# A change to a kernel

A Trainium2 kernel in raw Bass. Each change is traced through the code before it is run; then its result is given, and at the end why.

## The inputs

From the reference program:

~~~python
D_MODEL = 1024
BATCH = 1
SEQ = 512
DEPTH = 2
GRID_W = 64
CTX_LEN = 256
HEAD_DIM = 64
NORM_EPS = 1e-6
ROPE_BASE = 10000.0
POOL_WIDTH = 512
POOL_GROUPS = 4
POOL_WINDOWS = (2, 4, 8, 16)
POOL_GROUP_W = POOL_WIDTH // POOL_GROUPS
NA_HEADS = 8
NA_KH = 8
NA_KW = 16
NA_QC = 16
NA_KC = 32
SWA_HEADS = 8
SWA_KV_HEADS = 2
SWA_WINDOW = 128
SWA_BLOCK = 128
PEER_HEADS = 8
PEER_NKEYS = 128
PEER_EXPERTS = PEER_NKEYS * PEER_NKEYS
PEER_DKEY = 256
PEER_TOPK = 16
PEER_CHUNK = 128
NA_WIDTH = NA_HEADS * HEAD_DIM
SWA_Q_WIDTH = SWA_HEADS * HEAD_DIM
SWA_KV_WIDTH = SWA_KV_HEADS * HEAD_DIM
OFF_KN = 0
OFF_VN = OFF_KN + NA_WIDTH
OFF_KW = OFF_VN + NA_WIDTH
OFF_VW = OFF_KW + SWA_KV_WIDTH
CTX_KV_COLS = OFF_VW + SWA_KV_WIDTH
OFF_QN = CTX_KV_COLS
OFF_QW = OFF_QN + NA_WIDTH
OFF_A = OFF_QW + SWA_Q_WIDTH
OFF_G = OFF_A + POOL_WIDTH
IN_COLS = OFF_G + 3 * D_MODEL
kernel_name = 'hybrid_pool_natten_swa_peer_dit'
_drawn_inputs = setup_inputs
def setup_inputs(seed: int = 0) -> dict:
    key = jax.random.key(seed)
    ks = jax.random.split(key, 24)
    f32 = jnp.float32
    nrm = lambda k, shape, s: jax.random.normal(k, shape, f32) * s
    return {
        'x': nrm(ks[0], (BATCH, SEQ, D_MODEL), 1.0),
        'c': nrm(ks[1], (BATCH, D_MODEL), 1.0),
        'ctx': nrm(ks[2], (BATCH, CTX_LEN, D_MODEL), 1.0),
        'c_ctx': nrm(ks[3], (D_MODEL,), 1.0),
        'ada_w': nrm(ks[4], (DEPTH, D_MODEL, 6 * D_MODEL), D_MODEL ** -0.5),
        'ada_b': nrm(ks[5], (DEPTH, 6 * D_MODEL), 0.02),
        'norm1_g': 1.0 + nrm(ks[6], (DEPTH, D_MODEL), 0.02),
        'norm2_g': 1.0 + nrm(ks[7], (DEPTH, D_MODEL), 0.02),
        'w_in': nrm(ks[8], (DEPTH, D_MODEL, IN_COLS), D_MODEL ** -0.5),
        'pool_w': nrm(ks[9], (DEPTH, POOL_GROUPS, POOL_GROUP_W, POOL_GROUP_W), POOL_GROUP_W ** -0.5),
        'pool_scale': 1.0 + nrm(ks[10], (DEPTH, POOL_WIDTH), 0.1),
        'na_rpb': nrm(ks[11], (DEPTH, NA_HEADS, 2 * NA_KH - 1, 2 * NA_KW - 1), 0.1),
        'swa_sink': nrm(ks[12], (DEPTH, SWA_HEADS), 0.5),
        'w_branch_a': nrm(ks[13], (DEPTH, POOL_WIDTH, D_MODEL), POOL_WIDTH ** -0.5),
        'w_branch_b': nrm(ks[14], (DEPTH, NA_WIDTH, D_MODEL), NA_WIDTH ** -0.5),
        'w_branch_c': nrm(ks[15], (DEPTH, SWA_Q_WIDTH, D_MODEL), SWA_Q_WIDTH ** -0.5),
        'w_out': nrm(ks[16], (DEPTH, D_MODEL, D_MODEL), D_MODEL ** -0.5),
        'peer_wq': nrm(ks[17], (DEPTH, D_MODEL, PEER_HEADS * PEER_DKEY), D_MODEL ** -0.5),
        'peer_keys': nrm(ks[18], (DEPTH, PEER_HEADS, 2, PEER_NKEYS, PEER_DKEY // 2), (PEER_DKEY // 2) ** -0.5),
        'peer_u': nrm(ks[19], (DEPTH, PEER_EXPERTS, D_MODEL), D_MODEL ** -0.5),
        'peer_v': nrm(ks[20], (DEPTH, PEER_EXPERTS, D_MODEL), 0.5),
        'final_g': 1.0 + nrm(ks[21], (D_MODEL,), 0.02),
    }
def setup_inputs(seed=0):
    import zlib
    import numpy as np
    out = dict(_drawn_inputs(seed))
    spreads = {}
    factors = {'swa_sink': 8.0, 'final_g': 7.55, 'na_rpb': 2.688}
    for name, (base, spread) in spreads.items():
        noise = np.random.default_rng([zlib.crc32(name.encode()), seed]).standard_normal(out[name].shape)
        drawn = base * np.exp(spread * noise) if base else spread * noise
        out[name] = __import__('jax').numpy.asarray(drawn.astype(out[name].dtype))
    for name, factor in factors.items():
        out[name] = (out[name] * factor).astype(out[name].dtype)
    return out
~~~

## The kernel

This version passes the check below. Parts that the changes do not touch are left out, as marked.

~~~python
from contextlib import ExitStack, contextmanager
import concourse.bass as bass
from concourse import mybir
F32 = mybir.dt.float32
U32 = mybir.dt.uint32
ALU = mybir.AluOpType
ACT = mybir.ActivationFunctionType
AX = mybir.AxisListType
P = 128
D = 1024
KB = D // P
DEPTH = 2
SEQ, CTX = 512, 256
TOK = SEQ + CTX
LT, CT = SEQ // P, CTX // P
NT = LT + CT
GRID_W, QC, KC = 64, 16, 32
ROWS = SEQ // GRID_W
NCB = GRID_W // QC
HD = 64
PAIRS = 4
TW = 48
MODS = 6 * D
MCH = MODS // 512
AR = 4
POOLS = (2, 4, 8, 16)
PADL = 8
PADW = PADL + SEQ + PADL + PADL + CTX + PADL
HEADS, TOPK, NKEYS = 8, 16, 128
RING = 8
ITS = HEADS
SCALE = HD ** -0.5
EPS = 1e-6
LOW = -3.0e38
MASKED = -1.0e30
DB = KB // 2
def live_tiles(l):
    return NT if l < DEPTH - 1 else LT
def token_groups(l):
    return [(0, SEQ), (SEQ, CTX)] if l < DEPTH - 1 else [(0, SEQ)]
def key_start(n):
    return min(max(n * QC - 8, 0), GRID_W - KC)
class Steps:
    def __init__(self, eng, sem):
        self.eng, self.sem, self.n, self.at = eng, sem, 0, 0
    def done(self, instruction, held=None):
        instruction.then_inc(self.sem, 1)
        self.n += 1
        self.eng.wait_ge(self.sem, self.at + self.n)
        if held:
            self.eng.sem_inc(held, 1)
    @contextmanager
    def loop(self, count, per):
        first, outer = self.n, self.at
        with self.eng.Fori(0, count) as i:
            self.at = outer + i * per
            yield i
            assert self.n - first == per, f"the loop takes {self.n - first} steps"
        self.at = outer
        self.n = first + count * per
def build(nc, t):
    with ExitStack() as ctx:
        sb = lambda name, shape, dt=F32: ctx.enter_context(nc.sbuf_tensor(name, shape, dt))
        sem = lambda name: ctx.enter_context(nc.semaphore(name))
        per_layer = lambda name: [sem(f"{name}{l}") for l in range(DEPTH)]
        X = sb("X", [P, NT, D])
        H = sb("H", [P, NT, D])
        arena = sb("arena", [P, 33280])
# ... lines 69 to 81 left out
        PS = ctx.enter_context(nc.psum_tensor("PS", [P, 8, 512], F32))
        PSF = PS[:].rearrange("p b n -> p (b n)")
        def view(at, *dims):
            n = 1
            for d in dims:
                n *= d
            v = arena[:, at:at + n]
            if len(dims) == 2:
                return v.rearrange("p (a b) -> p a b", b=dims[1])
            if len(dims) == 3:
                return v.rearrange("p (a b c) -> p a b c", b=dims[1], c=dims[2])
            return v
        hT = view(27136, KB, TOK)
        qwT = view(0, PAIRS, TOK)
        kwT = view(3072, 2, TOK)
        Vw = view(4608, NT, P)
        VN = view(5376, 10, 512)
        oT = [view(10496 + 3072 * b, PAIRS, TOK) for b in range(3)]
        w_tok = view(10496, 10240)
        vn_st = view(20736, 2, 512)
        kdup = view(21760, 2, 2 * P)
        q_rot = view(22272, 2, 512)
        r_tmp = view(23296, 512)
        k_rot = view(23808, P)
        wqk = view(19712, 2, KB, P)
        k_st = view(21760, TOK)
        q_st = view(22528, TOK)
        prob = view(23296, 2, 640)
        probT = view(24576, 2, 5 * P)
        v_st = view(25856, 10, P)
        vw_st = view(5376, NT, P)
        q_2nd = view(26112, TOK)
        rpbT = H[:].rearrange("p a b -> p (a b)")[:, 0:8 * ROWS * TW].rearrange(
            "p (h r w) -> p h r w", h=8, r=ROWS)
# ... lines 116 to 132 left out
        U = view(12544, RING, D)
        V = view(12544 + RING * D, RING, D)
# ... lines 135 to 178 left out
        s_wqk = sem("s_wqk")
        a_z, a_zc, a_sk = sem("a_z"), sem("a_zc"), sem("a_sk")
        a_s, a_nm, a_p, a_n, a_t, a_pt, a_v, a_o, a_oc = [
            sem(x) for x in ("a_s", "a_nm", "a_p", "a_n", "a_t", "a_pt", "a_v", "a_o", "a_oc")]
# ... lines 183 to 196 left out
        def before(l, per):
            return sum(per(m) for m in range(l))
        NORM_TILES = [n for l in range(DEPTH) for n in (NT, live_tiles(l))] + [LT]
        HT_TILES = NORM_TILES[:-1] + [0]
# ... lines 201 to 210 left out
        NA, SWA = 0, 1
# ... lines 212 to 225 left out
        UN = [len(units(l, NA)) for l in range(DEPTH)]
        ZN = [4, 3]
        def unit_base(l, kind):
            return 2 + sum(2 * PAIRS * UN[m] for m in range(l)) + kind * PAIRS * UN[l]
        def z_base(l):
            return 1 + sum(PAIRS * ZN[m] for m in range(l))
        def q_tokens(kind, what, n):
            if what == "ctx":
                return lambda ap: ap[:, SEQ + n * P:SEQ + (n + 1) * P]
            if kind == SWA:
                return lambda ap: ap[:, n * P:(n + 1) * P]
            return lambda ap: ap[:, 0:SEQ].rearrange("p (r c) -> p r c", c=GRID_W)[:, :, n * QC:(n + 1) * QC]
        def flow(l, kind):
            return [(pp, x) for pp in range(1 + kind) for x in units(l, kind)]
        def bodies(eng, kind, body):
            if kind == SWA:
                with eng.Fori(0, 2) as g:
                    body(g * 2, g, False)
            else:
                with eng.Fori(0, PAIRS - 1) as p:
                    body(p, None, True)
                body(PAIRS - 1, None, False)
        def rounds(eng, l, body, steps=None, per=0):
            n = HEADS * live_tiles(l)
            body(0, 0, True, False)
            with (steps.loop((n - 2) // 2, 2 * per) if steps else eng.Fori(0, (n - 2) // 2)) as i:
                body(i * 2 + 1, 1, False, False)
                body(i * 2 + 2, 0, False, False)
            body(n - 1, 1, False, True)
        block = ctx.enter_context(nc.Block())
        @block.sync
        def _(sp):
# ... lines 258 to 263 left out
            for dst, name in ((ident, "ident"), (rope_cos, "rope_cos"), (rope_sin, "rope_sin"),
                              (na_mask, "na_mask"), (swa_mask, "swa_mask"), (iota, "iota"), (csil, "cc")):
                sp.dma_start(dst[:], t[name]).then_inc(s_const, 16)
            sp.dma_start(X[:, 0:LT, :], t["x"][0].rearrange("(t p) d -> p t d", p=P)).then_inc(s_x, 16)
            sp.dma_start(X[:, LT:NT, :], t["ctx"][0].rearrange("(t p) d -> p t d", p=P)).then_inc(s_x, 16)
# ... lines 269 to 276 left out
            def rows(l, which, parts, signal):
                for v in range(2):
                    for part in parts:
                        dst = gt[:, v] if part == 2 else modb[:, 2 * v + part]
                        for a in range(2):
                            row = t["mods_d"][l * MCH + 2 * (3 * which + part) + a, v:v + 1, :]
                            sp.dma_start(dst[:, a * 512:(a + 1) * 512], row.to_broadcast([P, 512])).then_inc(signal, 16)
            def shifts_scales(i):
                rows(i // 2, i % 2, (0, 1), n_in[i])
            def gate_rows(i):
                rows(i // 2, i % 2, (2,), s_gt)
            for r in range(AR):
                sp.wait_ge(s_mst[r], 1 + 16 * DEPTH * MCH // AR)
            shifts_scales(0)
            for l in range(DEPTH):
                if l:
                    sp.wait_ge(f_acc, 2 + it_base[l])
                sp.dma_start(sinks[:], t["sink"][l:l + 1, :].to_broadcast([P, 8])).then_inc(s_sink[l], 16)
                o = 0
                for c, n in enumerate((512, 256, 512)):
                    sp.dma_start(w_tok[:, o:o + KB * n], t["w_tok"][l, :, o:o + KB * n]).then_inc(s_wt[l][c], 16)
                    o += KB * n
                gate_rows(2 * l)
                for i in range(NT):
                    sp.wait_ge(s_vst, l * NT + i + 1)
                    sp.dma_start(t["vn_d"][l, i * P:(i + 1) * P, :], vn_st[:, i % 2, :]).then_inc(s_vout[i % 2], 16)
                for r in range(2):
                    sp.wait_ge(s_vout[r], 16 * (l + 1) * NT // 2)
                grid = t["vn_d"][l, 0:SEQ, :].rearrange("(r c) d -> r c d", c=GRID_W)
                for n in range(NCB):
                    for half in range(2):
                        for r in range(4):
                            sp.dma_start(VN[r * KC:(r + 1) * KC, 2 * n + half, :],
                                         grid[4 * half + r, key_start(n):key_start(n) + KC, :]).then_inc(s_vn[l], 16)
                for i in range(CT):
                    sp.dma_start(VN[:, 8 + i, :], t["vn_d"][l, SEQ + i * P:SEQ + (i + 1) * P, :]).then_inc(s_vn[l], 16)
                sp.wait_ge(n_t, c_base[2 * l + 1])
                sp.dma_start(rpbT, t["rpb"][l]).then_inc(s_rpb[l], 16)
                sp.wait_ge(s_tz[0], (l + 1) * NT)
                sp.wait_ge(s_tz[1], (l + 1) * NT)
                sp.wait_ge(s_tz[2], q_base[l + 1])
                with sp.Fori(0, PAIRS) as p:
                    sp.wait_ge(a_z, z_base(l) + p * ZN[l])
                    sp.dma_start(wqk, t["wqk"][p + l * PAIRS]).then_inc(s_wqk, 16)
                shifts_scales(2 * l + 1)
                sp.wait_ge(a_oc, unit_base(l, SWA))
                sp.dma_start(wpool, t["pool_w"][l]).then_inc(p_in, 16)
                sp.dma_start(pscale, t["pool_scale"][l]).then_inc(p_in, 16)
                for g in range(PAIRS):
                    if g >= 2:
                        sp.wait_ge(p_z, l * PAIRS + g - 1)
                    sp.dma_start(wa[:, g % 2], t["wa"][l, g]).then_inc(p_w[g % 2], 16)
                    if g:
# ... lines 330 to 361 left out
        def _(pe):
            pe.wait_ge(s_silu, 1)
            with pe.Fori(0, DEPTH * MCH // AR) as i:
                for r in range(AR):
                    pe.wait_ge(s_ada[r], 32 * i + 32)
                    pe.wait_ge(s_mod, AR * i + max(1, r - 2))
                    for k in range(KB):
                        mm = pe.matmul(PS[0:2, r, :], csil[:, k, :], ada[r][:, k, :], start=k == 0, stop=k == KB - 1)
                    mm.then_inc(s_mz, 1)
            def norm(i, tiles):
                for k in range(tiles):
                    pe.wait_ge(n_h, n_base[i] + k + 1)
                    for half in range(2):
                        x = 2 * k + half
                        if x >= 4:
                            pe.wait_ge(n_c, c_base[i] + x - 3)
                        for b in range(4):
                            mm = pe.transpose(PS[:, x % 4, b * P:(b + 1) * P],
                                              H[:, k, (4 * half + b) * P:(4 * half + b + 1) * P], ident[:])
                        mm.then_inc(n_t, 1)
            def tokens(l):
                nt = live_tiles(l)
                pe.wait_ge(n_c, c_base[2 * l + 1])
                def turn(k):
                    pe.wait_ge(s_kd, l * NT + k + 1)
                    if k:
                        pe.wait_ge(s_bc, bt_base[l] + k + min(k, nt))
                    for g in range(2):
                        mm = pe.transpose(PS[:, 6, g * P:(g + 1) * P], kdup[:, k % 2, g * P:(g + 1) * P], ident[:])
                    mm.then_inc(s_bt, 1)
                    if k < nt:
                        pe.wait_ge(s_qd, q_base[l] + k + 1)
                        for b in range(PAIRS):
                            mm = pe.transpose(PS[:, 7, b * P:(b + 1) * P], q_rot[:, k % 2, b * P:(b + 1) * P], ident[:])
                        mm.then_inc(s_bt, 1)
                for k in range(NT):
                    o = 0
                    for c, n in enumerate((512, 256, 512)):
# ... lines 400 to 412 left out
                        for kb in range(KB):
                            mm = pe.matmul(PS[:, 3 * (k % 2) + c, 0:n], hT[:, kb, k * P:(k + 1) * P], w[:, kb, :],
                                           start=kb == 0, stop=kb == KB - 1)
                        mm.then_inc(s_tz[c], 1)
                    if k:
                        turn(k - 1)
                turn(NT - 1)
                pe.wait_ge(s_vst, (l + 1) * NT)
                pe.wait_ge(s_bc, bt_base[l + 1])
            def attention(l, kind):
                todo = flow(l, kind)
                U = len(todo)
                def z(p, bank):
                    side, (t0, n) = 1 - bank // 2, ((0, SEQ), (SEQ, CTX))[bank % 2]
                    if bank == 0:
                        pe.wait_ge(s_wqk, p * 16 + 16 * (l * PAIRS + 1))
                    for k in range(KB):
                        mm = pe.matmul(PS[:, bank, 0:n], wqk[:, side, k, :], hT[:, k, t0:t0 + n],
                                       start=k == 0, stop=k == KB - 1)
                    mm.then_inc(a_z, 1)
                def body(p, g, more):
                    if kind == NA:
                        pe.wait_ge(a_zc, p * ZN[l] + (z_base(l) + ZN[l]))
                    else:
                        pe.wait_ge(a_sk, g * 3 + 3 * (2 * l + 1))
                    ub = p * UN[l] + unit_base(l, kind)
                    for u in range(U + 3 + more):
                        if u < U:
                            pp, (what, hh, n, s0) = todo[u]
                            ks, qs = k_st[hh * HD:(hh + 1) * HD], (q_st, q_2nd)[pp][hh * HD:(hh + 1) * HD]
                            at = 1024 * (u % 2)
                            lhs = qs[:, (SEQ if what == "ctx" else 0) + n * P:(SEQ if what == "ctx" else 0) + (n + 1) * P]
                            if u >= 2:
                                pe.wait_ge(a_p, ub + (u - 1))
                            if what == "lat":
                                if kind == NA:
                                    rhs = ks[:, 0:SEQ].rearrange("p (r c) -> p r c", c=GRID_W)[
                                        :, :, key_start(n):key_start(n) + KC]
                                else:
                                    rhs = ks[:, max(n - 1, 0) * P:min(n + 2, LT) * P]
                                pe.matmul(PSF[:, at + s0:at + 512], lhs, rhs, start=True, stop=True)
                            pe.matmul(PSF[:, at + 512:at + 768], lhs, ks[:, SEQ:TOK], start=True, stop=True).then_inc(a_s, 1)
                        w = u - 3
                        if 0 <= w < U:
                            pp, (what, hh, n, s0) = todo[w]
                            blocks = (768 - s0) // P
                            pe.wait_ge(a_pt, ub + (w + 1))
                            pe.wait_ge(a_oc, ub + (w - 1))
                            if w == 0:
                                pe.wait_ge(a_v, (g if kind == SWA else p) + (6 * l + 4 * kind + 1))
                            for b in range(5 - blocks, 5):
                                if kind == NA:
                                    v = v_st[:, (8 + b - 3) if b >= 3 else 2 * n + (b - 1), :]
                                else:
                                    v = vw_st[:, LT + b - 3 if b >= 3 else max(n - 1, 0) + b - (5 - blocks), :]
                                mm = pe.matmul(PS[:, 6 + w % 2, 0:P], v, probT[:, w % 2, b * P:(b + 1) * P],
                                               start=b == 5 - blocks, stop=b == 4)
                            mm.then_inc(a_o, 1)
                        w = u - 2
                        if 0 <= w < U:
                            blocks = (768 - todo[w][1][3]) // P
                            pe.wait_ge(a_n, ub + (w + 1))
                            pe.wait_ge(a_pt, ub + w)
                            for b in range(5 - blocks, 5):
                                mm = pe.transpose(PSF[:, 2048 + b * P:2048 + (b + 1) * P],
                                                  prob[:, w % 2, b * P:(b + 1) * P], ident[:])
                            mm.then_inc(a_t, 1)
                        if more and U <= u < U + ZN[l]:
                            z(p + 1, u - U)
                if kind == NA:
                    for bank in range(ZN[l]):
                        z(0, bank)
                bodies(pe, kind, body)
            def pool(l):
                groups = token_groups(l)
                ng = len(groups)
                def mix(g):
                    pe.wait_ge(p_pool, l * PAIRS + g + 1)
                    if g == 0:
                        pe.wait_ge(p_in, 32 * (l + 1))
                    else:
                        pe.wait_ge(p_ya, py_base[l] + ng * g)
                    for i, (t0, n) in enumerate(groups):
                        pe.matmul(PS[:, 4 + i, 0:n], wpool[:, g, :], pooled[:, t0:t0 + n], start=True, stop=True).then_inc(p_y, 1)
                for g in range(PAIRS):
                    pe.wait_ge(p_w[g % 2], 16 * (2 * l + g // 2 + 1))
                    if g >= 2:
                        pe.wait_ge(p_c, l * PAIRS + g - 1)
                    for i, (t0, n) in enumerate(groups):
                        for k in range(KB):
                            mm = pe.matmul(PS[:, 2 * (g % 2) + i, 0:n], wa[:, g % 2, k, :], hT[:, k, t0:t0 + n],
                                           start=k == 0, stop=k == KB - 1)
                    mm.then_inc(p_z, 1)
                    if g:
                        mix(g - 1)
                mix(PAIRS - 1)
                pe.wait_ge(p_ya, py_base[l + 1])
            def merge(l):
                groups = token_groups(l)
                base = 3 * KB * l
                with pe.Fori(0, KB // 2) as i:
                    for r in range(2):
                        pe.wait_ge(m_w[r], 16 * i + 16 * (l * KB // 2 + 1))
                        for b in range(3):
                            e = 3 * r + b
                            pe.wait_ge(m_m, 6 * i + (base + e + 1))
                            for s, (t0, n) in enumerate(groups):
                                for k in range(KB):
                                    mm = pe.matmul(PS[:, 4 * (e % 2) + s, 0:n], wgb[r][:, b * KB + k, :], hT[:, k, t0:t0 + n],
                                                   start=k == 0, stop=k == KB - 1)
                            mm.then_inc(m_z, 1)
                            for s, (t0, n) in enumerate(groups):
                                for k in range(PAIRS):
                                    mm = pe.matmul(PS[:, 4 * (e % 2) + 2 + s, 0:n], wgb[r][:, 3 * KB + b * PAIRS + k, :],
                                                   oT[b][:, k, t0:t0 + n], start=k == 0, stop=k == PAIRS - 1)
                            mm.then_inc(m_y, 1)
            def out_projection(l):
                pe.wait_ge(m_m, 2 + 3 * KB * (l + 1))
                nt = live_tiles(l)
                for x in range(2 * nt):
# ... lines 533 to 537 left out
                    for kb in range(KB):
                        mm = pe.matmul(PS[:, x % 4, :], mT[:, kb, k * P:(k + 1) * P], (wout_l, wout_r)[half][kb // DB][:, kb % DB, :],
                                       start=kb == 0, stop=kb == KB - 1)
                    mm.then_inc(g_z, 1)
            def queries(l):
                groups, nt = token_groups(l), live_tiles(l)
# ... lines 544 to 546 left out
                with pe.Fori(0, HEADS) as i:
                    for r in range(2):
                        pe.wait_ge(q_w[r], 16 * i + 16 * (l * HEADS + 1))
                        for s, (t0, n) in enumerate(groups):
                            for k in range(KB):
                                mm = pe.matmul(PS[:, 4 * r + s, 0:n], wqs[:, r, k, :], hT[:, k, t0:t0 + n],
                                               start=k == 0, stop=k == KB - 1)
                            mm.then_inc(q_z, 1)
                        pe.wait_ge(q_sc, 2 * i + (2 * HEADS * l + r + 1))
                        for k in range(nt):
                            if k % LT == 0:
                                pe.wait_ge(q_c, 2 * ng * i + (qz_base[l] + r * ng + k // LT + 1))
                            mm = pe.matmul(PSF[:, 2048 * r + 1024 + k * P:2048 * r + 1024 + (k + 1) * P],
                                           qb[:, r, k * P:(k + 1) * P], wqs[:, r, KB, :], start=True, stop=True)
                        mm.then_inc(q_s, 1)
            def experts(l):
                pe.wait_ge(q_sc, 2 + 2 * HEADS * (l + 1))
                with pe.Fori(0, live_tiles(l)) as k:
                    with pe.Fori(0, HEADS // 2) as hp:
                        for e in range(2):
                            it = k * HEADS + hp * 2 + (it_base[l] + e)
                            pe.wait_ge(f_acc, it + 1)
                            for s in range(TOPK):
                                pe.wait_ge(f_dg, it * TOPK + (s + 1))
                                pe.wait_ge(g_v[s % RING], it * 32 + 16 * (s // RING + 1))
                                for half in range(2):
                                    mm = pe.matmul(PS[:, 2 * e + half, :], diag[:, s % 4, :],
                                                   V[:, s % RING, half * 512:(half + 1) * 512],
                                                   start=s == 0, stop=s == TOPK - 1)
                                mm.then_inc(v_free, 1)
            for l in range(DEPTH):
                norm(2 * l, NT)
# ... lines 579 to 588 left out
        def _(act):
# ... lines 590 to 596 left out
            def norm(i, tiles):
                act.wait_ge(n_ss, i + 1)
                act.activation(ss[:, 2, :], ss[:, 1, :], ACT.Sqrt).then_inc(n_sq, 1)
                for x in range(2 * tiles):
                    k, half = x // 2, x % 2
                    act.wait_ge(n_t, c_base[i] + x + 1)
                    act.activation(hT[:, 4 * half:4 * half + 4, k * P:(k + 1) * P],
                                   PS[:, x % 4, :].rearrange("p (b n) -> p b n", n=P), ACT.Copy).then_inc(n_c, 1)
            def tokens(l):
                nt = live_tiles(l)
                def turn(k):
                    cols = slice(k * P, (k + 1) * P)
                    act.wait_ge(s_bt, bt_base[l] + k + min(k, nt) + 1)
                    act.activation(kwT[:, :, cols], PS[:, 6, 0:2 * P].rearrange("p (g n) -> p g n", n=P), ACT.Copy).then_inc(s_bc, 1)
                    if k < nt:
                        act.wait_ge(s_bt, bt_base[l] + k + min(k, nt) + 2)
                        act.activation(qwT[:, :, cols], PS[:, 7, :].rearrange("p (g n) -> p g n", n=P), ACT.Copy).then_inc(s_bc, 1)
                for k in range(NT):
                    act.wait_ge(s_tz[0], l * NT + k + 1)
                    done = l * NT // 2 + k // 2
                    if k >= 2:
                        act.wait_ge(s_vout[k % 2], 16 * done)
                    act.activation(vn_st[:, k % 2, :], PS[:, 3 * (k % 2), :], ACT.Copy).then_inc(s_vst, 1)
                    if k:
                        turn(k - 1)
                turn(NT - 1)
            def attention(l, kind):
                todo = flow(l, kind)
                U = len(todo)
                nq = SEQ if ZN[l] == 3 else TOK
                if kind == NA:
                    act.wait_ge(s_tz[2], q_base[l + 1])
                    act.wait_ge(s_bt, bt_base[l + 1])
                def copy(p, bank):
                    dst, (t0, n) = (k_st, q_st)[bank // 2], ((0, SEQ), (SEQ, CTX))[bank % 2]
                    act.wait_ge(a_z, p * ZN[l] + (z_base(l) + bank + 1))
                    out, src = dst[:, t0:t0 + n], PS[:, bank, 0:n]
                    if bank == 2:
                        out = out.rearrange("p (n r c) -> p n r c", r=ROWS, c=QC)
                        src = src.rearrange("p (r n c) -> p n r c", n=NCB, c=QC)
                    act.activation(out, src, ACT.Copy).then_inc(a_zc, 1)
                def body(p, g, more):
                    if kind == SWA:
                        act.activation(k_st, kwT[:, g, :], ACT.Copy).then_inc(a_sk, 1)
                        for pp, q in enumerate((q_st, q_2nd)):
                            act.activation(q[:, 0:nq], qwT[:, p + pp, 0:nq], ACT.Copy).then_inc(a_sk, 1)
                    ub = p * UN[l] + unit_base(l, kind)
                    for u in range(U + 3 + 2 * more):
                        w = u - 3
                        if 0 <= w < U:
                            pp, (what, hh, n, s0) = todo[w]
                            half = slice(hh * HD, (hh + 1) * HD)
                            act.wait_ge(a_o, ub + (w + 1))
                            src = PS[half, 6 + w % 2, 0:P]
                            dst = q_tokens(kind, what, n)(oT[1 + kind][half, p + pp, :])
                            if what == "lat" and kind == NA:
                                src = src.rearrange("p (r c) -> p r c", c=QC)
                            act.activation(dst, src, ACT.Copy).then_inc(a_oc, 1)
                        w = u - 2
                        if 0 <= w < U:
                            lo = todo[w][1][3] - P
                            act.wait_ge(a_t, ub + (w + 1))
                            if w >= 2:
                                act.wait_ge(a_o, ub + (w - 1))
                            act.activation(probT[:, w % 2, lo:640], PSF[:, 2048 + lo:2048 + 640], ACT.Copy).then_inc(a_pt, 1)
                        if u < U:
                            pp, (what, hh, n, s0) = todo[u]
                            c = att[:, u % 8, :]
                            at = 1024 * (u % 2)
                            act.wait_ge(a_nm, ub + (u + 1))
                            if u >= 2:
                                act.wait_ge(a_t, ub + (u - 1))
                            ins = act.activation(prob[:, u % 2, s0 - P:640], PSF[:, at + s0:at + 768], ACT.Exp,
                                                 bias=c[:, 1:2], scale=SCALE, accum_out=c[:, 2:3])
                            if kind == SWA:
                                ins = act.activation(c[:, 3:4], sink_st[:, 2 * pp + hh:2 * pp + hh + 1], ACT.Exp, bias=c[:, 1:2])
                            ins.then_inc(a_p, 1)
                        if u == 1:
                            act.wait_ge(a_o, ub)
                            if kind == NA:
                                act.activation(v_st, VN[:, :, bass.ds(p * P, P)], ACT.Copy).then_inc(a_v, 1)
                            else:
                                act.activation(vw_st[:, :, 0:HD], Vw[:, :, bass.ds(g * HD, HD)], ACT.Copy)
                                act.activation(vw_st[:, :, HD:P], Vw[:, :, bass.ds(g * HD, HD)], ACT.Copy).then_inc(a_v, 1)
                        if more and U < u <= U + ZN[l]:
                            copy(p + 1, u - U - 1)
                if kind == NA:
                    for bank in range(ZN[l]):
                        copy(0, bank)
                    act.wait_ge(s_vn[l], 16 * (8 * 4 + CT))
                bodies(act, kind, body)
            def pool(l):
                groups = token_groups(l)
                ng = len(groups)
                def mix(g):
                    for i, (t0, n) in enumerate(groups):
                        act.wait_ge(p_y, py_base[l] + ng * g + i + 1)
                        act.activation(oT[0][:, g, t0:t0 + n], PS[:, 4 + i, 0:n], ACT.Copy, scale=pscale[:, g:g + 1]).then_inc(p_ya, 1)
                act.wait_ge(p_pad, l + 1)
                act.wait_ge(p_in, 32 * (l + 1))
                for g in range(PAIRS):
                    act.wait_ge(p_z, l * PAIRS + g + 1)
                    if g:
                        act.wait_ge(p_pool, l * PAIRS + g)
                    for i, (t0, n) in enumerate(groups):
                        o = PADL if i == 0 else 3 * PADL + SEQ
                        ins = act.activation(a_pad[:, o:o + n], PS[:, 2 * (g % 2) + i, 0:n], ACT.Copy)
                    ins.then_inc(p_c, 1)
                    if g:
                        mix(g - 1)
                mix(PAIRS - 1)
            def merge(l):
                n = live_tiles(l) * P
                base = 3 * KB * l
                with act.Fori(0, KB // 2) as i:
                    for e in range(6):
                        act.wait_ge(m_z, 6 * i + (base + e + 1))
                        act.wait_ge(m_m, 6 * i + (base + e + 1))
                        act.activation(sig[:, e % 2, 0:n], PSF[:, 2048 * (e % 2):2048 * (e % 2) + n], ACT.Sigmoid).then_inc(m_sig, 1)
            def queries(l):
                groups = token_groups(l)
                ng = len(groups)
                with act.Fori(0, HEADS) as i:
                    for r in range(2):
                        for s, (t0, n) in enumerate(groups):
                            act.wait_ge(q_z, 2 * ng * i + (qz_base[l] + r * ng + s + 1))
                            if s == 0:
                                act.wait_ge(q_sc, 2 * i + (2 * HEADS * l + r + 1))
                            act.activation(qb[:, r, t0:t0 + n], PS[:, 4 * r + s, 0:n], ACT.Copy).then_inc(q_c, 1)
            def experts(l):
                act.wait_ge(q_s, 2 * HEADS * (l + 1))
                def exps(n, e):
                    act.wait_ge(f_nm, n + (it_base[l] + 1))
                    act.activation(top_ex[:, e, :], best[:], ACT.Exp, bias=red[:, 0:1],
                                   accum_out=red[:, 1 + 2 * e:2 + 2 * e]).then_inc(f_ex, 1)
                def diagonals(n, e, slots):
                    act.wait_ge(f_w, n + (it_base[l] + 1))
                    for s in slots:
                        act.wait_ge(v_free, n * TOPK + (it_base[l] * TOPK + RING + s - 3))
                        act.activation(diag[:, s % 4, :], ident[:], ACT.Copy, scale=wgt[:, e, s:s + 1]).then_inc(f_dg, 1)
                def body(n, e, first, last):
                    if not first:
                        diagonals(n - 1, 1 - e, range(0, TOPK // 2))
                    if not last:
                        exps(n + 1, 1 - e)
                    if not first:
                        diagonals(n - 1, 1 - e, range(TOPK // 2, TOPK))
                    act.wait_ge(u_free, n * TOPK + (it_base[l] * TOPK + RING + TOPK))
                    act.activation(act_out[:, e, :], act_in[:, e, :], ACT.Gelu).then_inc(f_gel, 1)
# ... lines 746 to 761 left out
        def _(dve):
            step = Steps(dve, s_dve)
            def square(k):
                step.done(dve.tensor_tensor_reduce(H[:, k, :], X[:, k, :], X[:, k, :], 1.0, 0.0, ALU.mult, ALU.add, ss[:, 0, k:k + 1]))
# ... lines 766 to 784 left out
            def rstd(i):
                dve.tensor_scalar(ss[:, 1, :], ss[:, 0, :], 1.0 / D, EPS, ALU.mult, ALU.add).then_inc(n_ss, 1)
                dve.wait_ge(n_sq, i + 1)
                step.done(dve.reciprocal(ss[:, 0, :], ss[:, 2, :]))
            def norm(l, which, tiles):
                i = 2 * l + which
                rstd(i)
                dve.wait_ge(n_in[i], 16 * 8)
                for k in range(tiles):
                    v = 0 if k < LT else 1
                    step.done(dve.scalar_tensor_tensor(H[:, k, :], X[:, k, :], ss[:, 0, k:k + 1], modb[:, 2 * v + 1, :], ALU.mult, ALU.mult))
                    dve.tensor_tensor(H[:, k, :], H[:, k, :], modb[:, 2 * v, :], ALU.add).then_inc(n_h, 1)
            def rotate(dst, src, nh, k):
                heads = lambda ap: ap.rearrange("p (h d) -> p h d", d=HD)
                wide = lambda ap: ap.rearrange("p (h a s f) -> p h a s f", a=2, s=2, f=16)
                step.done(dve.tensor_tensor(heads(dst), heads(src), rope_cos[:, k, :].unsqueeze(1).to_broadcast([P, nh, HD]), ALU.mult))
                tmp = r_tmp[:, 0:nh * HD]
                sin = rope_sin[:, k, :].rearrange("p (a s f) -> p a s f", s=2, f=16)
                for s in range(2):
                    step.done(dve.tensor_tensor(wide(tmp)[:, :, :, s, :], wide(src)[:, :, :, 1 - s, :],
                                                sin[:, :, s, :].unsqueeze(1).to_broadcast([P, nh, 2, 16]), ALU.mult))
                return dve.tensor_tensor(dst, dst, tmp, ALU.add)
# ... lines 807 to 850 left out
            def attention(l, kind):
                todo = flow(l, kind)
                U = len(todo)
                lat = 2 * NCB
                per = 2 * lat + 2 * U if kind == NA else 2 * 4 * (NCB - 1) + 4 * U + 1
                if kind == NA:
                    dve.wait_ge(s_rpb[l], 16)
                else:
                    dve.wait_ge(s_sink[l], 16)
                with step.loop(2 if kind == SWA else PAIRS, per) as g:
                    p = g * 2 if kind == SWA else g
                    ub = p * UN[l] + unit_base(l, kind)
                    if kind == SWA:
                        step.done(dve.tensor_copy(sink_st[:], sinks[:, bass.ds(p * 2, 4)]))
                    for u in range(U + 1):
                        if u < U:
                            pp, (what, hh, n, s0) = todo[u]
                            at = 1024 * (u % 2)
                            c = att[:, u % 8, :]
                            dve.wait_ge(a_s, ub + (u + 1))
                            softmax_bias(kind, todo, u, p * 2 + hh)
                            step.done(dve.tensor_reduce(c[:, 0:1], PSF[:, at + s0:at + 768], AX.X, ALU.max))
                            if kind == SWA:
                                step.done(dve.tensor_scalar(c[:, 0:1], c[:, 0:1], SCALE, sink_st[:, 2 * pp + hh:2 * pp + hh + 1], ALU.mult, ALU.max))
                                dve.tensor_scalar(c[:, 1:2], c[:, 0:1], -1.0, None, ALU.mult).then_inc(a_nm, 1)
                            else:
                                dve.tensor_scalar(c[:, 1:2], c[:, 0:1], -SCALE, None, ALU.mult).then_inc(a_nm, 1)
                        w = u - 1
                        if 0 <= w < U:
                            c = att[:, w % 8, :]
                            dve.wait_ge(a_p, ub + (w + 1))
                            if kind == SWA:
                                step.done(dve.tensor_tensor(c[:, 2:3], c[:, 2:3], c[:, 3:4], ALU.add))
                            step.done(dve.reciprocal(c[:, 0:1], c[:, 2:3]))
                            part = prob[:, w % 2, todo[w][1][3] - P:640]
                            dve.tensor_scalar(part, part, c[:, 0:1], None, ALU.mult).then_inc(a_n, 1)
            def pool(l):
                groups = token_groups(l)
                dve.wait_ge(a_o, unit_base(l, SWA) + PAIRS * UN[l])
                dve.memset(a_pad, 0.0).then_inc(p_pad, 1)
                for g, w in enumerate(POOLS):
                    dve.wait_ge(p_c, l * PAIRS + g + 1)
                    dve.wait_ge(p_inv, 16 * (l * PAIRS + g + 1))
                    if g:
                        dve.wait_ge(p_y, py_base[l] + len(groups) * g)
                    src, length, have = a_pad, PADW, 1
                    while have < w:
                        dst = win[:, have.bit_length() % 2, :]
                        length -= have
                        step.done(dve.tensor_tensor(dst[:, 0:length], src[:, 0:length], src[:, have:have + length], ALU.add))
                        src, have = dst, 2 * have
                    for i, (t0, n) in enumerate(groups):
                        o = PADL if i == 0 else 3 * PADL + SEQ
                        step.done(dve.tensor_tensor(pooled[:, t0:t0 + n], src[:, o - w // 2:o - w // 2 + n], inv_n[:, t0:t0 + n], ALU.mult))
                        ins = dve.tensor_tensor(pooled[:, t0:t0 + n], pooled[:, t0:t0 + n], a_pad[:, o:o + n], ALU.subtract)
                    ins.then_inc(p_pool, 1)
# ... lines 907 to 940 left out
            def queries(l):
                nt = live_tiles(l)
                table = S_all[:, 0:NT * 2 * HEADS * P].rearrange("p (k b n) -> p k b n", k=NT, n=P)
                with dve.Fori(0, HEADS) as i:
                    for r in range(2):
                        dve.wait_ge(q_s, 2 * i + (2 * HEADS * l + r + 1))
                        dve.tensor_copy(table[:, 0:nt, 2 * i + r, :],
                                        PSF[:, 2048 * r + 1024:2048 * r + 1024 + nt * P].rearrange("p (k n) -> p k n", n=P)).then_inc(q_sc, 1)
                dve.wait_ge(q_sc, 2 + 2 * HEADS * (l + 1))
            def top16(values, indices, rows, cut):
                step.done(dve.max(values[:, 0:8], rows), s_held)
                dve.max_index(indices[:, 0:8], values[:, 0:8], rows)
                step.done(dve.match_replace(cut, values[:, 0:8], rows, LOW), s_held)
                step.done(dve.max(values[:, 8:16], cut), s_held)
                return dve.max_index(indices[:, 8:16], values[:, 8:16], cut)
# ... lines 956 to 981 left out
                def products(n, e, slots):
                    for s in slots:
                        dve.wait_ge(g_u[s % RING], n * 32 + (base * 32 + 16 * (s // RING + 1)))
                        row = U[:, s % RING, :]
                        dve.tensor_tensor_reduce(row, row, h_st, 1.0, 0.0, ALU.mult, ALU.add,
                                                 act_in[:, e, s:s + 1]).then_inc(u_free, 1)
                def update(n, e):
                    tile = n // HEADS
                    v = 0 if l == DEPTH - 1 else tile // LT
                    row = X[:, tile, :]
                    dve.wait_ge(v_free, n * TOPK + (base * TOPK + RING + TOPK))
                    dve.tensor_tensor(x_upd, PSF[:, 1024 * e:1024 * (e + 1)], gt[:, v, :], ALU.mult).then_inc(f_acc, 1)
                    dve.wait_ge(f_acc, n + (base + 3))
                    step.done(dve.tensor_tensor(row, row, x_upd, ALU.add))
                def body(n, e, first, last):
                    step.done(dve.tensor_copy(h_st, H[:, n // HEADS, :]))
                    dve.tensor_copy(expert_v[:, e, :], expert_u[:, e, :]).then_inc(f_vidx, 1)
                    products(n, e, range(0, 4))
                    if not last:
                        route(n + 1, 1 - e, l)
                    products(n, e, range(4, TOPK))
                    dve.wait_ge(f_ex, n + (base + 1))
                    step.done(dve.reciprocal(red[:, 2:3], red[:, 1 + 2 * e:2 + 2 * e]))
                    step.done(dve.tensor_scalar(gate[:, e, :], top_ex[:, e, :], red[:, 2:3], None, ALU.mult))
                    dve.wait_ge(f_gel, n + (base + 1))
                    dve.tensor_tensor(wgt[:, e, :], gate[:, e, :], act_out[:, e, :], ALU.mult).then_inc(f_w, 1)
                    if not first:
                        update(n - 1, 1 - e)
# ... lines 1010 to 1036 left out
                def gather(ring, table, places, free, landed, n, s):
                    pool.wait_ge(free, n * TOPK + (base * TOPK + s + 1))
                    if not isinstance(n, int):
                        pool.sem_inc(s_held, 1)
                    pool.indirect_dma_start(ring[:, s % RING, :], None, table, bass.IndirectOffsetOnAxis(
                        ap=places[:, s:s + 1], axis=0)).then_inc(landed[s % RING], 16)
                def body(n, e, first, last):
                    pool.wait_ge(f_idx, n + (base + 1))
                    if not first:
                        pool.wait_ge(f_vidx, n + base)
                    for s in range(TOPK):
                        gather(U, t["peer_u"][l], expert_u[:, e, :], u_free, g_u, n, s)
                        if not first:
                            gather(V, t["peer_v"][l], expert_v[:, 1 - e, :], v_free, g_v, n - 1, s)
# ... lines 1051 to 1055 left out
def constants(np):
# ... lines 1057 to 1071 left out
        for t0, n in ((0, SEQ), (SEQ, CTX)):
            x = np.arange(n)
            inv_n[g, t0:t0 + n] = 1.0 / (np.clip(x - w // 2 + w, 0, n) - np.clip(x - w // 2, 0, n))
    return {
# ... lines 1076 to 1078 left out
        "iota": np.tile(np.arange(TOPK, dtype=np.float32), (P, 1)),
# ... lines 1080 to 1124 left out
def kernel(**inputs):
# ... lines 1126 to 1130 left out
    t = {k: nc.dram_tensor("in_" + k, a.shape, mybir.dt.from_np(a.dtype), kind="ExternalInput").ap() for k, a in arrays.items()}
    t["mods_d"] = nc.dram_tensor("mods_d", (DEPTH * MCH, 2, 512), F32).ap()
    t["vn_d"] = nc.dram_tensor("vn_d", (DEPTH, TOK, 512), F32).ap()
    t["out"] = nc.dram_tensor("out_0", (1, SEQ, D), F32, kind="ExternalOutput").ap()
# ... lines 1135 to 1140 left out
~~~

## The check

Each version is built for the chip and then run in the instruction-level simulator with its race detector on. The run must end, and the outputs must be finite and agree with the reference within bounds. A version can fail by a data race, a semaphore race, a deadlock, NaN or inf, wrong values, a read of memory that it has not written, or a refusal by the build. The simulator fills memory that was never written with NaN and refuses most reads of bytes that still belong to an earlier tile.

## Change 1, to the kernel above

~~~diff
--- before.py
+++ after.py
@@ -103,6 +103,7 @@
         q_rot = view(22272, 2, 512)
         r_tmp = view(23296, 512)
         k_rot = view(23808, P)
+        wqk_first = view(24576, 2, KB, P)
         wqk = view(19712, 2, KB, P)
         k_st = view(21760, TOK)
         q_st = view(22528, TOK)
@@ -296,6 +297,7 @@
                 for c, n in enumerate((512, 256, 512)):
                     sp.dma_start(w_tok[:, o:o + KB * n], t["w_tok"][l, :, o:o + KB * n]).then_inc(s_wt[l][c], 16)
                     o += KB * n
+                sp.dma_start(wqk_first, t["wqk"][l * PAIRS]).then_inc(s_wqk, 16)
                 gate_rows(2 * l)
                 for i in range(NT):
                     sp.wait_ge(s_vst, l * NT + i + 1)
@@ -315,9 +317,11 @@
                 sp.wait_ge(s_tz[0], (l + 1) * NT)
                 sp.wait_ge(s_tz[1], (l + 1) * NT)
                 sp.wait_ge(s_tz[2], q_base[l + 1])
-                with sp.Fori(0, PAIRS) as p:
-                    sp.wait_ge(a_z, z_base(l) + p * ZN[l])
-                    sp.dma_start(wqk, t["wqk"][p + l * PAIRS]).then_inc(s_wqk, 16)
+                if ZN[l] == 4:
+                    sp.dma_start(wqk[:, 0], t["wqk"][l * PAIRS, :, 0]).then_inc(s_wqk, 16)
+                with sp.Fori(0, PAIRS - 1) as p:
+                    sp.wait_ge(a_z, z_base(l) + ZN[l] + p * ZN[l])
+                    sp.dma_start(wqk, t["wqk"][p + (l * PAIRS + 1)]).then_inc(s_wqk, 16)
                 shifts_scales(2 * l + 1)
                 sp.wait_ge(a_oc, unit_base(l, SWA))
                 sp.dma_start(wpool, t["pool_w"][l]).then_inc(p_in, 16)
@@ -422,21 +426,19 @@
             def attention(l, kind):
                 todo = flow(l, kind)
                 U = len(todo)
-                def z(p, bank):
-                    side, (t0, n) = 1 - bank // 2, ((0, SEQ), (SEQ, CTX))[bank % 2]
-                    if bank == 0:
-                        pe.wait_ge(s_wqk, p * 16 + 16 * (l * PAIRS + 1))
+                def z(w, p, x, bank):
+                    side, (t0, n) = (0, 1, 1, 0)[x], ((0, SEQ), (SEQ, CTX))[x // 2]
                     for k in range(KB):
-                        mm = pe.matmul(PS[:, bank, 0:n], wqk[:, side, k, :], hT[:, k, t0:t0 + n],
+                        mm = pe.matmul(PS[:, bank, 0:n], w[:, side, k, :], hT[:, k, t0:t0 + n],
                                        start=k == 0, stop=k == KB - 1)
                     mm.then_inc(a_z, 1)
                 def body(p, g, more):
                     if kind == NA:
-                        pe.wait_ge(a_zc, p * ZN[l] + (z_base(l) + ZN[l]))
+                        pe.wait_ge(a_zc, p * ZN[l] + (z_base(l) + 3))
                     else:
                         pe.wait_ge(a_sk, g * 3 + 3 * (2 * l + 1))
                     ub = p * UN[l] + unit_base(l, kind)
-                    for u in range(U + 3 + more):
+                    for u in range(U + 3):
                         if u < U:
                             pp, (what, hh, n, s0) = todo[u]
                             ks, qs = k_st[hh * HD:(hh + 1) * HD], (q_st, q_2nd)[pp][hh * HD:(hh + 1) * HD]
@@ -452,8 +454,14 @@
                                     rhs = ks[:, max(n - 1, 0) * P:min(n + 2, LT) * P]
                                 pe.matmul(PSF[:, at + s0:at + 512], lhs, rhs, start=True, stop=True)
                             pe.matmul(PSF[:, at + 512:at + 768], lhs, ks[:, SEQ:TOK], start=True, stop=True).then_inc(a_s, 1)
+                        if u == 1 and kind == NA and ZN[l] == 4:
+                            pe.wait_ge(s_wqk, p * 16 + 16 * ((PAIRS + 1) * l + 2))
+                            pe.wait_ge(a_oc, ub)
+                            z(wqk, p, 3, 7)
                         w = u - 3
                         if 0 <= w < U:
+                            if w == 1 and kind == NA and ZN[l] == 4:
+                                pe.wait_ge(a_zc, p * ZN[l] + (z_base(l) + 4))
                             pp, (what, hh, n, s0) = todo[w]
                             blocks = (768 - s0) // P
                             pe.wait_ge(a_pt, ub + (w + 1))
@@ -477,11 +485,14 @@
                                 mm = pe.transpose(PSF[:, 2048 + b * P:2048 + (b + 1) * P],
                                                   prob[:, w % 2, b * P:(b + 1) * P], ident[:])
                             mm.then_inc(a_t, 1)
-                        if more and U <= u < U + ZN[l]:
-                            z(p + 1, u - U)
+                        if more and u >= U:
+                            if u == U:
+                                pe.wait_ge(s_wqk, p * 16 + 16 * ((PAIRS + 1) * l + ZN[l] - 1))
+                            z(wqk, p + 1, u - U, u - U)
                 if kind == NA:
-                    for bank in range(ZN[l]):
-                        z(0, bank)
+                    pe.wait_ge(s_wqk, 16 * ((PAIRS + 1) * l + 1))
+                    for x in range(3):
+                        z(wqk_first, 0, x, x)
                 bodies(pe, kind, body)
             def pool(l):
                 groups = token_groups(l)
@@ -627,11 +638,11 @@
                 if kind == NA:
                     act.wait_ge(s_tz[2], q_base[l + 1])
                     act.wait_ge(s_bt, bt_base[l + 1])
-                def copy(p, bank):
-                    dst, (t0, n) = (k_st, q_st)[bank // 2], ((0, SEQ), (SEQ, CTX))[bank % 2]
-                    act.wait_ge(a_z, p * ZN[l] + (z_base(l) + bank + 1))
+                def copy(p, x, bank):
+                    dst, (t0, n) = (q_st, k_st, k_st, q_st)[x], ((0, SEQ), (SEQ, CTX))[x // 2]
+                    act.wait_ge(a_z, p * ZN[l] + (z_base(l) + x + 1))
                     out, src = dst[:, t0:t0 + n], PS[:, bank, 0:n]
-                    if bank == 2:
+                    if x == 0:
                         out = out.rearrange("p (n r c) -> p n r c", r=ROWS, c=QC)
                         src = src.rearrange("p (r n c) -> p n r c", n=NCB, c=QC)
                     act.activation(out, src, ACT.Copy).then_inc(a_zc, 1)
@@ -641,7 +652,7 @@
                         for pp, q in enumerate((q_st, q_2nd)):
                             act.activation(q[:, 0:nq], qwT[:, p + pp, 0:nq], ACT.Copy).then_inc(a_sk, 1)
                     ub = p * UN[l] + unit_base(l, kind)
-                    for u in range(U + 3 + 2 * more):
+                    for u in range(U + 3 + more):
                         w = u - 3
                         if 0 <= w < U:
                             pp, (what, hh, n, s0) = todo[w]
@@ -671,6 +682,8 @@
                             if kind == SWA:
                                 ins = act.activation(c[:, 3:4], sink_st[:, 2 * pp + hh:2 * pp + hh + 1], ACT.Exp, bias=c[:, 1:2])
                             ins.then_inc(a_p, 1)
+                        if u == 1 and kind == NA and ZN[l] == 4:
+                            copy(p, 3, 7)
                         if u == 1:
                             act.wait_ge(a_o, ub)
                             if kind == NA:
@@ -678,11 +691,11 @@
                             else:
                                 act.activation(vw_st[:, :, 0:HD], Vw[:, :, bass.ds(g * HD, HD)], ACT.Copy)
                                 act.activation(vw_st[:, :, HD:P], Vw[:, :, bass.ds(g * HD, HD)], ACT.Copy).then_inc(a_v, 1)
-                        if more and U < u <= U + ZN[l]:
-                            copy(p + 1, u - U - 1)
+                        if more and u > U:
+                            copy(p + 1, u - U - 1, u - U - 1)
                 if kind == NA:
-                    for bank in range(ZN[l]):
-                        copy(0, bank)
+                    for x in range(3):
+                        copy(0, x, x)
                     act.wait_ge(s_vn[l], 16 * (8 * 4 + CT))
                 bodies(act, kind, body)
             def pool(l):
~~~

### Trace

**Step 1. The hunks.**
- Hunk 1: new name `wqk_first`, arena 24576 to 26624 (2048 floats).
- Hunk 2: SP loads pair 0 into `wqk_first` after the `w_tok` loads, on `s_wqk`.
- Hunk 3: for `ZN[l] == 4`, SP also loads `wqk[:, 0]` on `s_wqk`. The loop then runs three trips for pairs 1 to 3, with a shifted `a_z` wait.
- Hunk 4: PE `z` takes weights, x and bank, the order becoming q lat, k lat, k ctx, q ctx. The body wait on `a_zc` drops to +3.
- Hunk 5: at `u == 1`, PE computes x=3 into bank 7. At `w == 1` it waits for `a_zc` +4.
- Hunk 6: next pair's z at `u >= U`, with one `s_wqk` wait. The prologue uses `wqk_first`.
- Hunks 7 to 11: ACT `copy` takes x and bank. x=3 is copied at `u == 1`, and the body is one turn shorter.

**Step 2. Who else owns arena 24576 to 26624?**
Token names sit elsewhere: `w_tok` 10496 to 20736, `vn_st` to 21760, `kdup` to 22272, `q_rot` to 23296, `r_tmp` to 23808, `k_rot` to 23936, and `hT` from 27136. The ring `V` covers 20736 to 28928, so layer 1's load lands on it. SP first waits `f_acc` at `2 + it_base[l]`, and each `f_acc` step follows the `v_free` wait, hence the last PE read of `V`. In layer 0 SP has waited on every `s_mst[r]`. The layout of `ada` is left out, but those waits are the ones that guard `w_tok` as well. Closed.

**Step 3. Is `wqk_first` overwritten while it is being read?**
`probT` (24576 to 25856) and `v_st` (25856 to 27136) cover it. ACT writes `v_st` at `u == 1` and `probT` from u=2. Both follow `copy(0, 2, 2)`, which waits for `a_z >= z_base(l) + 3`, the completion of the third z. All reads are over by then.

**Step 4. x mapping.**
Sides (0, 1, 1, 0), groups `x // 2` = 0, 0, 1, 1, and destinations q, k, k, q agree. The old mapping had side 1 for k and side 0 for q. The rearranging copy is now at x=0, which is q lat. In layer 1 only x = 0, 1, 2 run, so q ctx is rightly absent.

**Step 5. `a_z` and `a_zc` counts.**
Layer 0 has base 1. The prologue gives 4, body 0 at u=1 gives 5, and the end of body 0 gives 8. Body 1 waits for `a_zc >= 4 + 1 + 3 = 8`, its u=1 gives 9, and so on. Body 3 ends at 17, which is `z_base(1)`. Layer 1 takes 3 per pair: 20, 23, 26, 29. The SP loop in layer 0 waits for 5, 9, 13, each after the fourth z that last reads `wqk`. In layer 1 it waits for 20, 23, 26. The counts hold.

**Step 6. PSUM.**
Scores use banks 0 and 1, or 2 and 3. Transposes use 4 and 5, and outputs use 6 + w%2. Bank 7 is next needed at w=1 (u=4). At u=1 PE waits for `a_oc >= ub`, meaning every output of the previous pair has been copied out. Before w=1 overwrites it, PE waits for `a_zc` +4, the ACT copy. The next-pair z into banks 0, 1, 2 at u = U, U+1, U+2 follows the `a_n` waits for units U-2 and U-1 in program order, so softmax has finished with those banks.
In the prologue, banks 0 to 2 were last used by token k=4 or an earlier one. PE has waited for `s_vst`, `s_kd` and the query copies through `turn`. The DVE token code is left out.

**Step 7. Is q ctx ready before use?**
The fourth copy is guaranteed from u=4. If `units` lists latent units first, context begins at u=8; `units` is left out. With `lat = 2 * NCB` = 8 and `u` counted in that order, nothing printed contradicts this. ACT's overwrite of `q_st[SEQ:]` follows `a_z`, which PE completes after the previous pair's score matmuls.

**Step 8. Circular waits?**
ACT at u=1 needs PE's z at u=1. That z needs `s_wqk`, `a_oc >= ub` (already produced) and no `a_p`. PE's u=4 wait needs ACT's u=1 only. SP reaches the `wqk[:, 0]` load once the token matmuls are done. No cycle.

**Step 9. `s_wqk` totals.**
Layer 0: `wqk_first` 16, `wqk[:, 0]` 32, then 48, 64, 80. PE waits for 16 in the prologue, 32 + 16p at u=1, and 48 + 16p at u=U. Layer 1: first load 96, loop 112, 128, 144. PE waits for 96, then 16p + 112. The totals match, provided each load has fully landed before the next one starts counting.

**Step 10. Can two of these loads be in flight against one wait?**
Layer 0, first wait: `pe.wait_ge(s_wqk, 16 * ((PAIRS + 1) * l + 1))` = 16, which must mean that `wqk_first` landed. SP issues `wqk_first`, then `gate_rows(0)`, the `s_vst` and `s_vout` waits, the `VN` loads, the `n_t` wait, the rpb load, and the three `s_tz` waits. It then issues `wqk[:, 0]` with `.then_inc(s_wqk, 16)`. Does any of those waits imply `wqk_first` landed? `s_vout` counts other DMAs. `s_tz` and `s_vst` come from token work, which never waits for `s_wqk`. PE's own wait for 16 comes after the token phase, whereas SP needs only the last token matmul. So nothing orders the second load after the first's completion or after the wait of 16.
The SP queue does not order them either. The Trainium skill's page on DMA bandwidth and descriptors says that completion is not FIFO per issuing engine. It adds that two in-flight DMAs sharing one semaphore can fill a threshold with a mix of partial increments. The wait for 16 can thus be met partly by `wqk[:, 0]`, with `wqk_first` incomplete.

**Step 11. Was this absent before, and is it elsewhere?**
Formerly each reload waited on `a_z` of the preceding pair, whose z had waited for the full `s_wqk`, so only one load was in flight. In layer 1 the loop's first trip waits for `a_z >= 20`, after PE waited for 96. In layer 0 the pair 1 load waits for `a_z >= 5`, after PE waited for 32. The only unordered pair is the first two loads of layer 0.

**Step 12. Weighing.**
Layout, banks, mappings and counts hold on the printed lines. The fault is the layer 0 wait `s_wqk >= 16`, reachable by increments of two unordered DMAs. In time the first load would normally have landed long before, so values would probably come out right. The missing order is structural, however, and a race detector should report it on every run. The same gap leaves the PE read of `wqk_first` unguarded, but the semaphore itself is where it should show first. The forecast is a semaphore race.

Verdict before the run: it fails with a semaphore race (chance of passing: 12 in 100).

### Result

The version passed the check.

## Why change 1 passed

A near version failed with a data race:

~~~text
RaceCondition: Single-core race (core 0)
WRITE(arena) without proper synchronization with prior op WRITE(arena) that updates s_wqk to 112, but this WRITE only waited on s_wqk >= 96. Both are SDMA packets (numbered per (queue, engine) ring, over the whole run, in the order their producers registered them): prior is packets on HWDGE queue of SP (qSPDynamicHW) engines 0,1,2,3,4,5,6,7,8,9,10,11,12,13,14,15 (#227 on engine 0); current is packets on HWDGE queue of SP (qSPDynamicHW) engines 0,1,2,3,4,5,6,7,8,9,10,11,12,13,14,15 (#228 on engine 0): same ring (engine 0), but no packet from #227 up to (not including) #228 carries DMB or WB, an [cut]
[cut]
~~~

From that version to this one:

~~~diff
--- before.py
+++ after.py
@@ -318,5 +318,6 @@
                 sp.wait_ge(s_tz[1], (l + 1) * NT)
                 sp.wait_ge(s_tz[2], q_base[l + 1])
-                sp.dma_start(wqk[:, 0], t["wqk"][l * PAIRS, :, 0]).then_inc(s_wqk, 16)
+                if ZN[l] == 4:
+                    sp.dma_start(wqk[:, 0], t["wqk"][l * PAIRS, :, 0]).then_inc(s_wqk, 16)
                 with sp.Fori(0, PAIRS - 1) as p:
                     sp.wait_ge(a_z, z_base(l) + ZN[l] + p * ZN[l])
@@ -487,5 +488,5 @@
                         if more and u >= U:
                             if u == U:
-                                pe.wait_ge(s_wqk, p * 16 + 16 * ((PAIRS + 1) * l + 3))
+                                pe.wait_ge(s_wqk, p * 16 + 16 * ((PAIRS + 1) * l + ZN[l] - 1))
                             z(wqk, p + 1, u - U, u - U)
                 if kind == NA:
~~~

The riskiest point is that several loads share `s_wqk`. Each must be ordered before the next.

Layer 0 issues `wqk_first` (16), then `wqk[:, 0]` (32). Between them SP stores `vn_st` to `vn_d` on the same queue and waits `sp.wait_ge(s_vout[r], 16 * (l + 1) * NT // 2)`. Each store has 128 partitions, so k = 16. The DMA page says each engine's increment lands only after all that engine's earlier writes, so a full `s_vout` implies that `wqk_first` and its increments landed. That the checker accepts the pair for this reason is likely; no message says so.

The pair 1 load waits `a_z` at 5 in layer 0. The z that brings `a_z` to 5, the fourth z of pair 0, `z(wqk, p, 3, 7)`, runs after PE waited `s_wqk` at 32.

The near version also loaded `wqk[:, 0]` in layer 1, raising `s_wqk` from 96 to 112. With `ZN[l]` = 3 no x=3 z exists, so the `a_z >= 20` wait carried only PE's wait for 96, the message's value. The next load could overwrite `wqk` while the 112 load was in flight. `if ZN[l] == 4:` removes that load, and `ZN[l] - 1` lowers PE's layer 1 wait from 128 + 16p to 112 + 16p to match.

On a chip. No chip run of this version is shown, and a pass in the simulator leaves that open.

The trace in hindsight. Step 10 went wrong. It dismissed the decisive wait with "`s_vout` counts other DMAs" and concluded that nothing orders the second load after the first. It cited that completion is not FIFO per issuing engine, but left out the same passage's rule: a semaphore increment lands only after every earlier write from that SDMA engine. The passage's counterexample is a later DMA with k = 1. Here the `vn_st` stores span 128 partitions, use all 16 engines and are issued after `wqk_first`, and SP waits for their full counts before `wqk[:, 0]`. The printed shapes and the SP program order showed this.

Step 12 then called the wait for 16 reachable by two unordered DMAs and left the PE read of `wqk_first` "unguarded"; both fall with step 10. So does the last sentence of step 11, which calls the first two loads of layer 0 an unordered pair. Step 1 also miscounts the hunks: the diff has ten, so the ACT changes are hunks 7 to 10. The `s_wqk` and `a_z` counts in steps 5, 9 and 11 recount correctly.

To carry over. When two HWDGE loads on one queue, each on all 16 engines, share one semaphore, check whether a later DMA on the same queue and on all 16 engines, issued after the first load, is waited on in full before the second: by the increment ordering rule that orders them. Then check that every load, in every layer, has a consumer wait before the next load reuses its buffer.
